# A change to a kernel

A Trainium2 kernel in raw Bass. Each change is traced through the code before it is run; then its result is given, and at the end why.

## The inputs

From the reference program:

~~~python
D_MODEL = 1024
BATCH = 1
SEQ = 512
DEPTH = 1
CHUNK = 64
MIX_WIDTH = D_MODEL
M_HEADS = 4
M_HEAD_DIM = 128
M_WIDTH = M_HEADS * M_HEAD_DIM
CONV_WIDTH = 4
A_HEADS = 4
A_HEAD_DIM = 128
A_WIDTH = A_HEADS * A_HEAD_DIM
IDX_HEADS = 4
IDX_DIM = 64
TOPK_KEYS_MAX = 256
Q_BLOCK = 128
ROPE_THETA = 500000.0
ROPE_FRACTION_DIV = 4
N_EXPERTS = 64
N_GROUPS = 8
TOPK_GROUPS = 4
TOPK_EXPERTS = 8
D_EXPERT = 256
D_SHARED = 256
ROUTE_SCALE = 2.5
EXPERT_BLOCK = 512
NORM_EPS = 1e-6
STAB_INIT = -1e30
SPLIT_SIZES = (M_WIDTH, M_WIDTH, M_WIDTH, M_WIDTH, M_HEADS, M_HEADS, A_WIDTH, A_HEAD_DIM, A_HEAD_DIM, IDX_HEADS * IDX_DIM, IDX_DIM, IDX_HEADS)
IN_DIM = 4 * M_WIDTH + 2 * M_HEADS + A_WIDTH + 2 * A_HEAD_DIM + IDX_HEADS * IDX_DIM + IDX_DIM + IDX_HEADS
kernel_name = "hymba_mlstm_dsa_moe_block"
_drawn_inputs = setup_inputs
def setup_inputs(seed: int = 0) -> dict:
    key = jax.random.key(seed)
    ks = jax.random.split(key, 32)
    L, D = DEPTH, D_MODEL
    def nrm(k, shape, scale):
        return jax.random.normal(k, shape, jnp.float32) * scale
    def gain(k, shape):
        return 1.0 + 0.02 * jax.random.normal(k, shape, jnp.float32)
    return {
        "x": nrm(ks[0], (BATCH, SEQ, D), 1.0),
        "c": nrm(ks[1], (BATCH, D), 1.0),
        "w_ada": nrm(ks[2], (L, D, 6 * D), 0.3 * D ** -0.5),
        "b_ada": nrm(ks[3], (L, 6 * D), 0.02),
        "g_mix_pre": gain(ks[4], (L, D)),
        "g_mix_post": gain(ks[5], (L, D)),
        "g_ffn_pre": gain(ks[6], (L, D)),
        "g_ffn_post": gain(ks[7], (L, D)),
        "w_in": nrm(ks[8], (L, D, IN_DIM), D ** -0.5),
        "conv_w": nrm(ks[9], (L, CONV_WIDTH, 2 * M_WIDTH), CONV_WIDTH ** -0.5),
        "conv_b": nrm(ks[10], (L, 2 * M_WIDTH), 0.02),
        "b_igate": nrm(ks[11], (L, M_HEADS), 0.1),
        "b_fgate": jnp.linspace(3.0, 6.0, M_HEADS, dtype=jnp.float32)[None, :] + nrm(ks[12], (L, M_HEADS), 0.02),
        "g_mlstm_head": gain(ks[13], (L, M_WIDTH)),
        "g_idx_k": gain(ks[14], (L, IDX_DIM)),
        "b_idx_k": nrm(ks[15], (L, IDX_DIM), 0.02),
        "w_out": nrm(ks[16], (L, MIX_WIDTH, D), MIX_WIDTH ** -0.5),
        "w_router": nrm(ks[17], (L, D, N_EXPERTS), D ** -0.5),
        "b_router": nrm(ks[18], (L, N_EXPERTS), 0.01),
        "w_exp_gate": nrm(ks[19], (L, N_EXPERTS, D, D_EXPERT), D ** -0.5),
        "w_exp_up": nrm(ks[20], (L, N_EXPERTS, D, D_EXPERT), D ** -0.5),
        "w_exp_down": nrm(ks[21], (L, N_EXPERTS, D_EXPERT, D), D_EXPERT ** -0.5),
        "w_sh_gate": nrm(ks[22], (L, D, D_SHARED), D ** -0.5),
        "w_sh_up": nrm(ks[23], (L, D, D_SHARED), D ** -0.5),
        "w_sh_down": nrm(ks[24], (L, D_SHARED, D), D_SHARED ** -0.5),
    }
def setup_inputs(seed=0):
    import zlib
    import numpy as np
    out = dict(_drawn_inputs(seed))
    spreads = {}
    factors = {'g_mix_pre': 4.184,
     'g_mix_post': 6.293,
     'g_ffn_pre': 2.804,
     'g_ffn_post': 8.0,
     'conv_b': 8.0,
     'b_igate': 8.0,
     'g_mlstm_head': 7.945,
     'g_idx_k': 6.413,
     'b_idx_k': 6.936}
    for name, (base, spread) in spreads.items():
        noise = np.random.default_rng([zlib.crc32(name.encode()), seed]).standard_normal(out[name].shape)
        drawn = base * np.exp(spread * noise) if base else spread * noise
        out[name] = __import__('jax').numpy.asarray(drawn.astype(out[name].dtype))
    for name, factor in factors.items():
        out[name] = (out[name] * factor).astype(out[name].dtype)
    return out
~~~

## The kernel

This version passes the check below. Parts that the changes do not touch are left out, as marked.

~~~python
from contextlib import ExitStack
import numpy as np
import concourse.bass as bass
from concourse import mybir
F32 = mybir.dt.float32
FR = mybir.dt.float32r
BF16 = mybir.dt.bfloat16
I32 = mybir.dt.int32
ALU = mybir.AluOpType
ACT = mybir.ActivationFunctionType
AX = mybir.AxisListType
P = 128
SEQ = 512
D = 1024
NT = SEQ // P
# ... lines 16 to 19 left out
IH = 4
# ... lines 21 to 36 left out
MAX_EXTRA = SEQ * 8 // CAP
STEPS = (SEQ - 1) // CAP
MEAN = SEQ * 8 // E_N
# ... lines 40 to 49 left out
IK0 = IQ0 + IH * IDIM
IW0 = IK0 + IDIM
NAT_W = IW0 + IH
# ... lines 53 to 70 left out
def constants():
# ... lines 72 to 84 left out
    k[:, K_PADROW] = SEQ + 1 + i
    k[:, K_PART] = i
    for half, at_cos, at_sin in ((ROT_A, K_COSA, K_SINA), (ROT_I, K_COSI, K_SINI)):
        inv = np.exp(-np.log(np.float32(THETA)) * np.arange(half, dtype=np.float32) * np.float32(1.0 / half))
        ang = np.arange(SEQ, dtype=np.float32)[:, None] * inv.astype(np.float32)[None, :]
# ... lines 90 to 92 left out
def set_cap(n):
# ... lines 94 to 96 left out
    MAX_EXTRA = SEQ * 8 // CAP
    STEPS = (SEQ - 1) // CAP
# ... lines 99 to 101 left out
        self.eng, self.sem, self.n = eng, sem, 0
# ... lines 103 to 105 left out
        self.eng.wait_ge(self.sem, self.n)
SLOTS = 4
SLOT_W = 2176
NAT_PIECES = [(1852, 272), (1586, 266), (1320, 266), (1056, 264), (792, 264), (528, 264), (264, 264), (0, 264)]
QK_PIECES = 4
ADA = [("ada", s, q) for s in range(2) for q in range(4)]
ROWS = [("row", s, q) for s in range(2, 5) for q in range(4)]
LAST_ROW = [("last", 5, q) for q in range(4)]
ITEMS = [("nat", n, 0) for n in range(5)] + [("qk", n, 0) for n in range(QK_PIECES)] + [("nat", n, 0) for n in range(5, 8)]
STREAM = (ADA + ITEMS[0:2] + ROWS[0:2] + ITEMS[2:3] + ROWS[2:5] + ITEMS[3:5] + ROWS[5:7] + ITEMS[5:8]
          + LAST_ROW[0:1] + ITEMS[8:9] + LAST_ROW[1:2] + ITEMS[9:10] + LAST_ROW[2:3] + ITEMS[10:] + LAST_ROW[3:4]
          + ROWS[7:])
def stage_in(nc, A, G):
    with ExitStack() as own:
        def sb(name, shape, dt=F32):
            return own.enter_context(nc.sbuf_tensor(name, shape, dt))
        G.used, held = [], G.held[0]
        def sem(name):
            G.used.append(held.enter_context(nc.semaphore("in_" + name)))
            return G.used[-1]
        k, nat, qkc, rows, maskb, cols, ps = G.k, G.nat, G.qkc, G.rows, G.maskb, G.cols, G.ps
        ident = k[:, K_ID:K_ID + P]
        free = G.side[:, :]
        stage = free[:, 0:SLOTS * SLOT_W].rearrange("p (s n) -> p s n", s=SLOTS)
        tmp = free[:, SLOTS * SLOT_W:SLOTS * SLOT_W + 1024].rearrange("p (b n) -> p b n", b=2)
        work = free[:, SLOTS * SLOT_W + 1024:SLOTS * SLOT_W + 1536]
        x_in = G.main[:, 0:NT * D].rearrange("p (i d) -> p i d", i=NT)
        hf = G.main[:, 0:KC * SEQ].rearrange("p (c t) -> p c t", c=KC)
        xn = G.main[:, G.QKC:G.QKC + NT * D].rearrange("p (i d) -> p i d", i=NT)
        acc = maskb[:, :, :].rearrange("p i t -> p (i t)").rearrange("p (s n) -> p s n", s=2)
        hhi = sb("hT_hi", [P, KC, SEQ], FR)
        hlo = sb("hT_lo", [P, KC, SEQ], FR)
        whi = sb("w_hi", [P, 2, SLOT_W], FR)
        wlo = sb("w_lo", [P, 2, SLOT_W], FR)
        flat = G.xt[:, :, :].rearrange("p i d -> p (i d)")
        RAW = 4 * (SEQ + CONV - 1)
        raw = flat[:, 0:RAW].rearrange("p (b n) -> p b n", b=4)
        ropet = flat[:, RAW:RAW + 4 * NT * HEADS * ROT_A].rearrange("p (n i h d) -> p n i h d", n=4, i=NT, h=HEADS)
        ikT = flat[0:IDIM, 3200:3200 + SEQ]
        lnb = flat[:, 3712:3712 + NT * IDIM].rearrange("p (i d) -> p i d", i=NT)
        cT = sb("cT", [P, KC])
        cs = sb("cs", [P, KC])
        gpre = sb("gpre", [P, KC])
        bcol = sb("bcol", [P, 2, KC])
        modA = sb("modA", [P, KC])
        modB = sb("modB", [P, KC])
        colrows = sb("colrows", [44, P])
        gik = sb("gik", [P, IDIM])
        bik = sb("bik", [P, IDIM])
        ss = sb("ss", [P, 4 * NT])
        rs = sb("rs", [P, 4 * NT])
        iqT = raw[0:IDIM, :, CONV - 1:]
        iwS = flat[:, 3104:3104 + NT * IH].rearrange("p (i h) -> p i h", i=NT)
        relu = tmp
        top8 = flat[:, 3136:3144]
        s_in = sem("small")
        s_c = sem("c_landed")
        s_bias = sem("biases_landed")
        s_x = sem("x")
        landed = [sem(f"piece_landed{i}") for i in range(SLOTS)]
        s_ada_used = sem("ada_piece_used")
        s_row_used = sem("row_piece_used")
        s_last_used = sem("last_row_piece_used")
        s_scaled = sem("last_row_piece_scaled")
        dch, ach, pch = sem("dve_chain"), sem("act_chain"), sem("pool_chain")
        s_silu = sem("c_silu")
        s_ssq = sem("x_squares")
        s_ms = sem("x_mean_square")
        s_rt = sem("x_root")
        s_xn = sem("x_normed")
        s_cols = sem("cols_transposed")
        s_colsd = sem("cols_copied")
        s_mod = sem("mod_columns")
        s_modd = sem("mod_ready")
        s_xT = sem("x_transposed")
        s_hf = sem("h_modulated")
        s_hhi = sem("h_hi")
        s_hlo = sem("h_lo")
        s_whi = sem("w_hi_ready")
        s_wlo = sem("w_lo_ready")
# ... lines 186 to 191 stand in the diff
        s_ln = sem("ik_normed")
        s_lnr = sem("ik_root")
        s_rope = sem("indexer_rotated")
        s_iT = sem("indexer_transposed")
        s_iTd = sem("indexer_T_copied")
        s_rel = sem("indexer_products")
        s_relu = sem("indexer_relu")
        s_sc = sem("indexer_summed")
        s_iw = sem("indexer_weights")
        first, n_out = [], 0
        for kind, _, _ in ITEMS:
            first.append(n_out)
            n_out += NT if kind == "nat" else 2
        QK_FIRST = first[5]
        IDX_DONE = first[2]
        freed, count = [], {"ada": 0, "row": 0, "last": 0}
        for piece in STREAM:
            if piece[0] in count:
                count[piece[0]] += 1
                freed.append(({"row": s_row_used, "ada": s_ada_used, "last": s_last_used}[piece[0]], count[piece[0]]))
            else:
                freed.append((s_wlo, ITEMS.index(piece) + 1))
        place = {piece: n for n, piece in enumerate(STREAM)}
        def arrived(eng, piece):
            n = place[piece]
            eng.wait_ge(landed[n % SLOTS], 16 * (n // SLOTS + 1))
            return n % SLOTS
        def width(piece):
            return NAT_PIECES[piece[1]][1] if piece[0] == "nat" else 256
        block = own.enter_context(nc.Block())
        @block.sync
        def _(sp):
            sp.dma_start(cT[:, :], A["c"].rearrange("a (p c) -> (a p) c", c=KC)).then_inc(s_c, 16)
            w_ada = A["w_ada"][0].rearrange("(p c) n -> p c n", c=KC)
            w_in = A["w_in"][0].rearrange("(p c) n -> p c n", c=KC)
            for n, piece in enumerate(STREAM):
                kind, a, b = piece
                if n >= SLOTS:
                    sp.wait_ge(*freed[n - SLOTS])
                if kind in ("ada", "row", "last"):
                    dst = stage[:, n % SLOTS, 0:2 * D].rearrange("p (c n) -> p c n", c=2)
                    src = w_ada[:, 2 * b:2 * b + 2, a * D:(a + 1) * D]
                else:
                    w = width(piece)
                    c0 = a * 256 if kind == "qk" else QK_W + NAT_PIECES[a][0]
                    dst = stage[:, n % SLOTS, 0:KC * w].rearrange("p (c n) -> p c n", c=KC)
                    src = w_in[:, :, c0:c0 + w]
                sp.dma_start(dst, src).then_inc(landed[n % SLOTS], 16)
                if n == 1:
                    sp.dma_start(x_in, A["x"][0].rearrange("(i p) d -> p i d", p=P)).then_inc(s_x, 16)
        @block.gpsimd
        def _(pool):
            step = Chain(pool, pch)
            nc.gpsimd.memset(rows[:, :, :], 0.0).then_inc(s_zero, 1)
            nc.gpsimd.memset(raw[:, :, 0:CONV - 1], 0.0).then_inc(s_zero, 1)
            def low_part(m):
                n = KC * width(ITEMS[m])
                pool.wait_ge(s_whi, m + 1)
                nc.gpsimd.tensor_tensor(wlo[:, m % 2, 0:n], stage[:, place[ITEMS[m]] % SLOTS, 0:n],
                                        whi[:, m % 2, 0:n].bitcast(F32), ALU.subtract).then_inc(s_wlo, 1)
            def rope(at, heads, dim, half, cos_at, sin_at, last):
                v = nat[:, :, at:at + heads * dim].rearrange("p i (h d) -> p i h d", h=heads)
                x1, x2 = v[:, :, :, 0:half], v[:, :, :, half:2 * half]
                def table(c):
                    t = k[:, c:c + NT * half].rearrange("p (i o d) -> p i o d", i=NT, o=1)
                    return t.broadcast_to([P, NT, heads, half])
                t = [ropet[:, n, :, 0:heads, 0:half] for n in range(4)]
                nc.gpsimd.tensor_tensor(t[0], x1, table(cos_at), ALU.mult)
                nc.gpsimd.tensor_tensor(t[1], x2, table(sin_at), ALU.mult)
                nc.gpsimd.tensor_tensor(t[2], x2, table(cos_at), ALU.mult)
                step(nc.gpsimd.tensor_tensor(t[3], x1, table(sin_at), ALU.mult))
                nc.gpsimd.tensor_tensor(x1, t[0], t[1], ALU.subtract)
                ins = nc.gpsimd.tensor_tensor(x2, t[2], t[3], ALU.add)
                step(ins) if last is None else ins.then_inc(last, 1)
            for m in range(3):
                low_part(m)
            pool.wait_ge(s_in, 16 * 8)
            pool.wait_ge(s_natd, IDX_DONE)
            nc.gpsimd.tensor_scalar(iwS[:, :, :], nat[:, :, IW0:IW0 + IH], (IH ** -0.5) * (IDIM ** -0.5), None,
                                    ALU.mult).then_inc(s_iw, 1)
            rope(IQ0, IH, IDIM, ROT_I, K_COSI, K_SINI, None)
# ... lines 273 to 277 left out
            pool.wait_ge(s_natd, first[5])
# ... lines 279 to 285 left out
                    slot = place[LAST_ROW[m - 7]] % SLOTS
                    for c in range(2):
                        ins = nc.gpsimd.tensor_tensor(rows[:, 3, :], rows[:, 3, :], stage[:, slot, c * D:(c + 1) * D], ALU.add)
                        if c == 0:
                            step(ins)
                        else:
                            ins.then_inc(s_last_used, 1)
                    pool.wait_ge(s_last_used, m - 6)
        @block.scalar
        def _(act):
            step = Chain(act, ach)
            act.dma_start(k[:, :], A["consts"]).then_inc(s_in, 16)
            act.dma_start(gpre[:, :], A["g_mix_pre"].rearrange("a (p c) -> (a p) c", c=KC)).then_inc(s_in, 16)
            act.dma_start(bcol[:, :, :], A["b_ada"][0, 0:2 * D].rearrange("(s p c) -> p s c", s=2, c=KC)).then_inc(s_in, 16)
            act.dma_start(colrows[0:32, :], A["conv_w"][0].rearrange("j (n p) -> (j n) p", p=P)).then_inc(s_in, 16)
            act.dma_start(colrows[32:40, :], A["conv_b"][0].rearrange("(n p) -> n p", p=P)).then_inc(s_in, 16)
            act.dma_start(colrows[40:44, :], A["g_mlstm_head"][0].rearrange("(n p) -> n p", p=P)).then_inc(s_in, 16)
            act.dma_start(gik[:, :], A["g_idx_k"].broadcast_to([P, IDIM])).then_inc(s_in, 16)
            act.dma_start(bik[:, :], A["b_idx_k"].broadcast_to([P, IDIM])).then_inc(s_in, 16)
            act.dma_start(G.gb[:, 0:1], A["b_igate"].rearrange("a h -> h a")).then_inc(s_bias, 16)
            act.dma_start(G.gb[:, 1:2], A["b_fgate"].rearrange("a h -> h a")).then_inc(s_bias, 16)
            act.wait_ge(s_zero, 1)
            act.dma_start(rows[0:1, :, :], A["b_ada"][:, 2 * D:6 * D].rearrange("a (s d) -> a s d", s=4)).then_inc(s_bias, 16)
            act.wait_ge(s_c, 16)
            nc.scalar.activation(cs[:, :], cT[:, :], ACT.Silu).then_inc(s_silu, 1)
            act.wait_ge(s_x, 16)
            for i in range(NT):
                nc.scalar.activation(xn[:, i, :], x_in[:, i, :], ACT.Square, accum_out=ss[:, i:i + 1]).then_inc(s_ssq, 1)
            act.wait_ge(s_ms, 1)
            step(nc.scalar.activation(rs[:, 0:NT], ss[:, NT:2 * NT], ACT.Sqrt))
            nc.scalar.activation(rs[:, NT:2 * NT], rs[:, 0:NT], ACT.Copy).then_inc(s_rt, 1)
            act.wait_ge(s_xn, 1)
            for i in range(NT):
                nc.scalar.activation(xn[:, i, :], x_in[:, i, :], ACT.Copy, scale=rs[:, i:i + 1]).then_inc(s_xn, 1)
            def high_part(m):
                n = KC * width(ITEMS[m])
                slot = arrived(act, ITEMS[m])
                if m >= 2:
                    act.wait_ge(s_nat, first[m - 1])
                nc.scalar.activation(whi[:, m % 2, 0:n], stage[:, slot, 0:n], ACT.Copy).then_inc(s_whi, 1)
            high_part(0)
            act.wait_ge(s_modd, 1)
            for c in range(KC):
                act.wait_ge(s_xT, c + 1)
                nc.scalar.activation(hf[:, c, :], ps[:, c, :], ACT.Identity, bias=modB[:, c:c + 1],
                                     scale=modA[:, c:c + 1]).then_inc(s_hf, 1)
            high_part(1)
            def copy_nat(m):
                c0, w = NAT_PIECES[ITEMS[m][1]]
                for i in range(NT):
                    n = first[m] + i
                    act.wait_ge(s_nat, n + 1)
                    nc.scalar.activation(nat[:, i, c0:c0 + w], ps[:, n % 4, 0:w], ACT.Copy).then_inc(s_natd, 1)
            copy_nat(0)
            high_part(2)
            copy_nat(1)
            high_part(3)
            act.wait_ge(s_lnv, 1)
            nc.scalar.activation(rs[:, NT:2 * NT], ss[:, 2 * NT:3 * NT], ACT.Sqrt).then_inc(s_lnr, 1)
            copy_nat(2)
            for t in range(NT):
                act.wait_ge(s_iT, t + 1)
                nc.scalar.activation(iqT[:, :, t * P:(t + 1) * P],
                                     ps[0:IDIM, 4 + t % 2, :].rearrange("p (h t) -> p h t", h=IH), ACT.Copy).then_inc(s_iTd, 1)
            act.wait_ge(s_iT, NT + 1)
            nc.scalar.activation(ikT[:, :], ps[0:IDIM, 6, :], ACT.Copy).then_inc(s_iTd, 1)
            high_part(4)
            for i in range(1, NT):
                for h in range(IH):
                    u = (i - 1) * IH + h
                    act.wait_ge(s_rel, u + 1)
                    if u >= 2:
                        act.wait_ge(s_sc, u - 1)
                    w = P * (i + 1)
                    nc.scalar.activation(relu[:, u % 2, 0:w], ps[:, 4 + u % 4, 0:w], ACT.Relu).then_inc(s_relu, 1)
            copy_nat(3)
            high_part(5)
            copy_nat(4)
            high_part(6)
            def silu_qk(c):
# ... lines 366 to 371 stand in the diff
                n = QK_FIRST + c
                act.wait_ge(s_nat, n + 1)
# ... lines 374 to 379 stand in the diff
                    slot = arrived(act, LAST_ROW[q])
                    for b in range(2):
                        w = stage[:, slot, b * D:(b + 1) * D]
                        ins = nc.scalar.activation(w, w, ACT.Copy, scale=cs[:, 2 * q + b:2 * q + b + 1])
# ... lines 384 to 394 stand in the diff
        def _(dve):
            step = Chain(dve, dch)
            def modulation(piece, dst, s_done, n):
                _, s, q = piece
                slot = arrived(dve, piece)
                for c in range(2):
                    w, by = stage[:, slot, c * D:(c + 1) * D], cs[:, 2 * q + c:2 * q + c + 1]
                    if piece == ("ada", s, 0) and c == 0:
                        ins = nc.vector.tensor_scalar(dst, w, by, None, ALU.mult)
                    else:
                        ins = nc.vector.scalar_tensor_tensor(dst, w, by, dst, ALU.mult, ALU.add)
                    if c == 0:
                        step(ins)
                    else:
                        ins.then_inc(s_done, 1)
                dve.wait_ge(s_done, n + 1)
            dve.wait_ge(s_silu, 1)
            for n, piece in enumerate(ADA):
                modulation(piece, acc[:, piece[1], :], s_ada_used, n)
                if n == 3:
                    dve.wait_ge(s_cols, 1)
                    nc.vector.tensor_copy(cols[:, 0:44], ps[:, 6, 0:44]).then_inc(s_colsd, 1)
                    dve.wait_ge(s_ssq, NT)
                    nc.vector.tensor_scalar(ss[:, NT:2 * NT], ss[:, 0:NT], 1.0 / D, EPS, ALU.mult, ALU.add).then_inc(s_ms, 1)
                    dve.wait_ge(s_rt, 1)
                    nc.vector.reciprocal(rs[:, 0:NT], rs[:, NT:2 * NT]).then_inc(s_xn, 1)
            dve.wait_ge(s_mod, 1)
            step(nc.vector.tensor_tensor(modB[:, :], ps[:, 7, 0:KC], bcol[:, 0, :], ALU.add))
            step(nc.vector.scalar_tensor_tensor(modA[:, :], ps[:, 7, KC:2 * KC], 1.0, bcol[:, 1, :], ALU.add, ALU.add))
            nc.vector.tensor_tensor(modA[:, :], modA[:, :], gpre[:, :], ALU.mult).then_inc(s_modd, 1)
            for c in range(KC):
                dve.wait_ge(s_hf, c + 1)
                nc.vector.tensor_copy(hhi[:, c, :], hf[:, c, :]).then_inc(s_hhi, 1)
            for c in range(KC):
                dve.wait_ge(s_hhi, c + 1)
                nc.vector.tensor_tensor(hlo[:, c, :], hf[:, c, :], hhi[:, c, :].bitcast(F32), ALU.subtract).then_inc(s_hlo, 1)
            dve.wait_ge(s_bias, 48)
            for n, piece in enumerate(ROWS[0:5]):
                modulation(piece, rows[:, piece[1] - 2, :], s_row_used, n)
            dve.wait_ge(s_natd, IDX_DONE)
            ik = nat[:, :, IK0:IK0 + IDIM]
            mean = rs[:, 3 * NT:4 * NT]
            def wide(ap):
                return ap.rearrange("p (i o) -> p i o", o=1).broadcast_to([P, NT, IDIM])
            step(nc.vector.tensor_reduce(mean, ik, AX.X, ALU.add))
            step(nc.vector.tensor_scalar(mean, mean, 1.0 / IDIM, None, ALU.mult))
            step(nc.vector.tensor_tensor(lnb[:, :, :], ik, wide(mean), ALU.subtract))
            sq = work[:, 0:NT * IDIM].rearrange("p (i d) -> p i d", i=NT)
            step(nc.vector.tensor_tensor(sq, lnb[:, :, :], lnb[:, :, :], ALU.mult))
            step(nc.vector.tensor_reduce(ss[:, 3 * NT:4 * NT], sq, AX.X, ALU.add))
            nc.vector.tensor_scalar(ss[:, 2 * NT:3 * NT], ss[:, 3 * NT:4 * NT], 1.0 / IDIM, EPS, ALU.mult, ALU.add).then_inc(s_lnv, 1)
            dve.wait_ge(s_lnr, 1)
            step(nc.vector.reciprocal(rs[:, 2 * NT:3 * NT], rs[:, NT:2 * NT]))
            step(nc.vector.tensor_tensor(lnb[:, :, :], lnb[:, :, :], wide(rs[:, 2 * NT:3 * NT]), ALU.mult))
            gk = gik[:, :].rearrange("p (o d) -> p o d", o=1).broadcast_to([P, NT, IDIM])
            bk = bik[:, :].rearrange("p (o d) -> p o d", o=1).broadcast_to([P, NT, IDIM])
            step(nc.vector.tensor_tensor(lnb[:, :, :], lnb[:, :, :], gk, ALU.mult))
            nc.vector.tensor_tensor(ik, lnb[:, :, :], bk, ALU.add).then_inc(s_ln, 1)
            for n, piece in enumerate(ROWS[5:7]):
                modulation(piece, rows[:, piece[1] - 2, :], s_row_used, 5 + n)
            dve.wait_ge(s_iw, 1)
            for i in range(1, NT):
                w = P * (i + 1)
                sc = maskb[:, i, 0:w]
                for h in range(IH):
                    u = (i - 1) * IH + h
                    dve.wait_ge(s_relu, u + 1)
                    if h:
                        dve.wait_ge(s_sc, u)
                        nc.vector.scalar_tensor_tensor(sc, relu[:, u % 2, 0:w], iwS[:, i, h:h + 1], sc,
                                                       ALU.mult, ALU.add).then_inc(s_sc, 1)
# ... lines 466 to 477 stand in the diff
                    if j < CONV - 1:
                        step(ins)
                    else:
                        ins.then_inc(s_conv, 1)
            conv_at = {(2, 12): 0, (3, 0): 1, (3, 3): 2, (3, 5): 3, (3, 8): 4, (3, 10): 5, (3, 13): 6, (3, 15): 7}
            dve.wait_ge(s_sc, (NT - 1) * IH)
            for i in range(1, NT):
                w = P * (i + 1)
                sc, wk = maskb[:, i, 0:w], work[:, 0:w]
                step(nc.vector.memset(sc[0:CHUNK, w - CHUNK:w], FMASK))
                for r in range(TOPK // 8):
                    if (i, r) in conv_at:
                        conv(conv_at[i, r])
                    src = sc if r == 0 else wk
                    step(nc.vector.max(top8[:, :], src))
                    step(nc.vector.match_replace(wk, top8[:, :], src, FMIN))
                step(nc.vector.tensor_tensor(wk, wk, sc, ALU.is_equal))
                step(nc.vector.tensor_scalar(sc, wk, NEG, None, ALU.mult))
            nc.vector.tensor_copy(maskb[:, 0, 0:P], k[:, K_CAUSAL:K_CAUSAL + P])
            for n, piece in enumerate(ROWS[7:12]):
                modulation(piece, rows[:, piece[1] - 2, :], s_row_used, 7 + n)
        @block.tensor
        def _(pe):
            pe.wait_ge(s_in, 16 * 8)
            nc.tensor.transpose(ps[:, 6, 0:44], colrows[:, :], ident[0:44, 0:44]).then_inc(s_cols, 1)
            def sum_modulation(s):
                for c in range(KC):
                    ins = nc.tensor.matmul(ps[:, 7, s * KC + c:s * KC + c + 1], acc[:, s, c:D:KC], k[:, K_ONES:K_ONES + 1],
                                           start=True, stop=True)
                if s:
                    ins.then_inc(s_mod, 1)
            pe.wait_ge(s_ada_used, len(ADA) // 2)
            sum_modulation(0)
            pe.wait_ge(s_xn, NT + 1)
            pe.wait_ge(s_colsd, 1)
            for c in range(KC - 1):
                for i in range(NT):
                    ins = nc.tensor.transpose(ps[:, c, i * P:(i + 1) * P], xn[:, i, c:D:KC], ident)
                ins.then_inc(s_xT, 1)
            pe.wait_ge(s_ada_used, len(ADA))
            sum_modulation(1)
            pe.wait_ge(s_modd, 1)
            for i in range(NT):
                ins = nc.tensor.transpose(ps[:, KC - 1, i * P:(i + 1) * P], xn[:, i, KC - 1:D:KC], ident)
            ins.then_inc(s_xT, 1)
            PARTS = ((hhi, whi), (hlo, whi), (hhi, wlo))
            def project(m):
                kind, a, _ = ITEMS[m]
                w = width(ITEMS[m])
                pe.wait_ge(s_whi, m + 1)
                if m == 0:
                    for j, (hp, wp) in enumerate(PARTS):
                        wt = wp[:, 0, 0:KC * w].rearrange("p (c n) -> p c n", c=KC)
                        for i in range(NT):
                            for c in range(KC):
                                if i == 0:
                                    pe.wait_ge((s_hhi, s_hlo, s_wlo)[j], (c + 1, c + 1, 1)[j])
                                ins = nc.tensor.matmul(ps[:, i, 0:w], hp[:, c, i * P:(i + 1) * P], wt[:, c, :],
                                                       start=j == 0 and c == 0, stop=j == 2 and c == KC - 1)
                            if j == 2:
                                ins.then_inc(s_nat, 1)
                    return
                pe.wait_ge(s_wlo, m + 1)
                for i in range(NT if kind == "nat" else 2):
                    n = first[m] + i
                    if n >= 4:
                        pe.wait_ge(s_natd, n - 3)
                    for j, (hp, wp) in enumerate(PARTS):
                        wt = wp[:, m % 2, 0:KC * w].rearrange("p (c n) -> p c n", c=KC)
                        for c in range(KC):
                            lhsT = hp[:, c, i * P:(i + 1) * P] if kind == "nat" else wt[:, c, i * P:(i + 1) * P]
                            rhs = wt[:, c, :] if kind == "nat" else hp[:, c, :]
                            ins = nc.tensor.matmul(ps[:, n % 4, 0:w if kind == "nat" else SEQ], lhsT, rhs,
                                                   start=j == 0 and c == 0, stop=j == 2 and c == KC - 1)
                    ins.then_inc(s_nat, 1)
            pe.wait_ge(s_hf, KC)
            project(0)
            project(1)
            project(2)
            pe.wait_ge(s_rope, 1)
            for i in range(NT):
                if i >= 2:
                    pe.wait_ge(s_iTd, i - 1)
                for h in range(IH):
# ... lines 562 to 568 left out
            for i in range(1, NT):
                for h in range(IH):
                    u = (i - 1) * IH + h
# ... lines 572 to 577 left out
def stage_attention(nc, A, G):
    with ExitStack() as own:
# ... lines 580 to 582 left out
        def sem(name):
            G.used.append(held.enter_context(nc.semaphore("att_" + name)))
            return G.used[-1]
        k, nat, qkc, rows, maskb, cols, ps = G.k, G.nat, G.qkc, G.rows, G.maskb, G.cols, G.ps
# ... lines 587 to 600 left out
        ga = sb("gate_a", [HEADS, SEQ])
        gf = sb("gate_f", [HEADS, SEQ])
        gt = sb("gate_t", [HEADS, SEQ])
# ... lines 604 to 668 left out
        def _(act):
            step = Chain(act, ach)
            for h in range(HEADS + 1):
                act.wait_ge(s_qT, h + 1)
                at = AQ0 + h * DH
                nc.scalar.activation(nat[:, :, at:at + DH], ps[:, 2 + h, :].rearrange("p (i t) -> p i t", i=NT),
                                     ACT.Copy).then_inc(s_qTd, 1)
            act.wait_ge(s_absf, 1)
            step(nc.scalar.activation(gt[:, :], gt[:, :], ACT.Exp, scale=-1.0))
            nc.scalar.activation(gt[:, :], gt[:, :], ACT.Ln, bias=1.0).then_inc(s_lse, 1)
            act.wait_ge(s_em, 1)
            nc.scalar.activation(gt[:, :], gt[:, :], ACT.Exp, scale=-1.0).then_inc(s_emd, 1)
# ... lines 681 to 689 left out
            for h in range(HEADS):
# ... lines 691 to 693 left out
                for j in range(NT):
                    w = SEQ - P * j
                    bias = aN[:, 0, j, h:h + 1]
                    ins = nc.scalar.activation(dm[:, h % 2, TRI[j]:TRI[j] + P], md[:, NT * (h % 2) + j, :], ACT.Exp, bias=bias)
                    if w > P:
                        ins = nc.scalar.activation(dm[:, h % 2, TRI[j] + P:TRI[j] + w], ps[:, h % 2, P * (j + 1):SEQ],
# ... lines 700 to 709 left out
            def exp_unit(u):
# ... lines 711 to 714 left out
                nc.scalar.activation(pr[:, u % 3, 0:w], lg[:, u % 2, 0:w], ACT.Exp, bias=nm[:, u % 2:u % 2 + 1], scale=SCALE,
                                     accum_out=rsum[:, u % 2:u % 2 + 1]).then_inc(s_ex, 1)
            def copy_pT(u):
# ... lines 718 to 721 left out
                nc.scalar.activation(prT[:, u % 2, 0:w], ps[:, 3 + u % 3, 0:w], ACT.Copy).then_inc(s_pTd, 1)
# ... lines 723 to 728 left out
        def _(dve):
# ... lines 730 to 752 left out
            one = k[0:HEADS, K_ONES:K_ONES + 1].broadcast_to([HEADS, SEQ])
# ... lines 754 to 768 left out
            def weigh(h):
                for j in range(NT):
                    u, w = NT * h + j, SEQ - P * j
# ... lines 772 to 812 left out
            def mask_unit(u):
# ... lines 814 to 818 left out
                nc.vector.tensor_tensor_reduce(out=lg[:, u % 2, 0:w], in0=ps[:, u % 3, 0:w], in1=maskb[:, i, 0:w], scale=1.0,
# ... lines 820 to 833 left out
            def copy_head(h):
                dve.wait_ge(s_hT, h + 1)
                nc.vector.tensor_scalar(catT[:, h, :], ps[:, 7, :], cols[:, 40 + h:41 + h], None, ALU.mult).then_inc(s_hTd, 1)
# ... lines 837 to 849 left out
        def _(pe):
# ... lines 851 to 880 left out
            def scores(h):
                if h == 0:
                    pe.wait_ge(s_rowd, 8)
                for j in range(NT):
# ... lines 885 to 887 left out
                    nc.tensor.matmul(ps[:, 2 + u % 2, 0:SEQ - P * j], qkc[:, HEADS + h, j * P:(j + 1) * P], qkc[:, h, j * P:SEQ],
# ... lines 889 to 956 left out
def stage_route(nc, A, G):
    with ExitStack() as own:
# ... lines 959 to 961 left out
        def sem(name):
            return own.enter_context(nc.semaphore("route_" + name))
# ... lines 964 to 976 left out
        tmp = G.arena[:, 4608:5632]
# ... lines 978 to 1048 left out
        def _(act):
            def squares(i, n):
# ... lines 1051 to 1058 left out
                nc.scalar.activation(tmp.rearrange("p (a b) -> p a b", a=2), src, ACT.Square,
# ... lines 1060 to 1062 left out
            def copy_h2T(i):
                act.wait_ge(s_h2T, 2 * i + 2)
                nc.scalar.activation(h2T[:, 4:8, i * P:(i + 1) * P], ps[:, 2 * i + 1, :].rearrange("p (c t) -> p c t", c=4),
                                     ACT.Copy).then_inc(s_h2Td, 1)
# ... lines 1067 to 1078 left out
        def _(dve):
# ... lines 1080 to 1089 left out
            for i in range(NT):
                root(i, 0)
                nc.vector.scalar_tensor_tensor(tmp, ps[:, 2 * i:2 * i + 2, :].rearrange("p a b -> p (a b)"), rt[:, i, 0:1],
# ... lines 1093 to 1096 left out
                nc.vector.tensor_tensor(xt[:, i, :], xt[:, i, :], tmp, ALU.add).then_inc(s_x2, 1)
# ... lines 1098 to 1177 left out
        def _(pe):
# ... lines 1179 to 1196 left out
            def shared(f, m, t0, t1):
# ... lines 1198 to 1200 left out
                if m == 1 and t1 == SEQ:
# ... lines 1202 to 1227 left out
            for m in range(2):
                shared(0, m, (NT - 1) * P, SEQ)
            shared(1, 0, 0, SEQ)
            places()
            shared(1, 1, 0, SEQ)
# ... lines 1233 to 1238 left out
def stage_experts(nc, A, G):
    with ExitStack() as own:
        def sb(name, shape, dt=F32):
            return own.enter_context(nc.sbuf_tensor(name, shape, dt))
        def sem(name):
            return own.enter_context(nc.semaphore(name))
# ... lines 1245 to 1274 left out
        def gather_rows(pool, slot, n, rows=CAP):
            return pool.indirect_dma_start(out=xg[0:rows, slot, :], out_offset=None, in_=G.h2_rows,
                                           in_offset=bass.IndirectOffsetOnAxis(ap=sidx[0:rows, n:n + 1], axis=0),
                                           bounds_check=SEQ - 1, oob_is_err=False)
# ... lines 1279 to 1281 left out
        with ExitStack() as inner:
# ... lines 1283 to 1304 left out
            s_sc = isem("scattered")
# ... lines 1306 to 1322 left out
                def step(t, n, ahead):
                    e = RING * t + n
                    if ahead(RING):
                        sp.wait_ge(s_wlo, 2 * e + 2)
                        load_gate_up(sp, RING * t + (n + RING), n, s_wgu[n])
                    if ahead(2):
                        sp.wait_ge(s_dn, e + 1)
                        load_down(sp, RING * t + (n + 2), n % 2, s_wd[n % 2])
                turns(sp, step)
            @block.gpsimd
            def _(pool):
                nc.gpsimd.memset(xg[:, :, :], 0.0).then_inc(s_zero, 1)
                for n in range(2):
                    pool.dma_start(G.y_rows[SEQ + n * 64:SEQ + (n + 1) * 64, :], G.xt[0:64, 0, :]).then_inc(s_sc, 16)
# ... lines 1337 to 1352 left out
                def count_of(e):
                    return pool.value_load(G.count_tab[0:1, bass.ds(e, 1)], min_val=0, max_val=SEQ)
                def step(t, n, ahead):
                    e = RING * t + n
                    if ahead(3):
                        pool.wait_ge(s_idx, e + 4)
                        pool.wait_ge(s_xp, e + 2)
                        pool.sem_inc(s_passed, 1)
                        count = count_of(e + 3)
                        by_size(count, SIZES, lambda rows: gather_rows(pool, (n + 3) % 2, (n + 3) % RING, rows).then_inc(s_g[(n + 3) % 2], 16))
                    pool.wait_ge(s_ya, e + 2)
                    pool.wait_ge(s_yd, e + 2)
                    pool.wait_ge(s_sidx, e + 2)
                    pool.wait_ge(s_sc, 16 * e + 32)
                    pool.sem_inc(s_passed, 1)
                    count = count_of(e)
                    by_size(count, SIZES, lambda rows: add_rows(pool, n % 2, rows).then_inc(s_sc, 16))
                turns(pool, step)
                pool.wait_ge(s_sc, 16 * E_N + 32)
            @block.scalar
            def _(act):
                def high_half(t, n, half):
# ... lines 1375 to 1378 left out
                    nc.scalar.activation(whi[:, half], wgu[n % RING][:, :, HALF * half:HALF * (half + 1), :]
                                         .rearrange("p m c f -> p c m f"), ACT.Copy).then_inc(s_whi, 1)
                def x_high(t, n):
# ... lines 1382 to 1385 left out
                    nc.scalar.activation(xhi[:, :, :], ps[:, 0:2, :].rearrange("p b (c t) -> p (b c) t", t=P)[:, :, 0:CAP],
                                         ACT.Copy).then_inc(s_xhi, 1)
# ... lines 1388 to 1394 left out
                def store_shared(i):
                    act.wait_ge(s_sdn, i + 1)
                    nc.scalar.activation(ysh[i].rearrange("p (a b) -> p a b", a=2), ps[:, 4 + 2 * (i % 2):6 + 2 * (i % 2), :],
                                         ACT.Copy).then_inc(s_sdc, 1)
# ... lines 1399 to 1411 left out
                def step(t, n, ahead):
                    e = RING * t + n
                    if ahead(2):
                        high_half(t, n + 2, 0)
                    if ahead(1):
                        silu(t, n + 1)
                    if ahead(2):
                        x_high(t, n + 2)
                        high_half(t, n + 2, 1)
                    act.wait_ge(s_dn, e + 1)
                    act.wait_ge(s_sc, 16 * e + 16)
                    nc.scalar.activation(yb[:, n % 2, 0:512], ps[0:CAP, 4, :], ACT.Copy,
                                         scale=found[:, n, 1:2]).then_inc(s_ya, 1)
                turns(act, step)
            @block.vector
            def _(dve):
# ... lines 1428 to 1475 left out
                def step(t, n, ahead):
                    e = RING * t + n
                    if ahead(2):
                        low_half(t, n + 2, 0)
                    if ahead(3):
                        dve.wait_ge(s_ya, e + 1)
                        dve.wait_ge(s_yd, e + 1)
                        dve.wait_ge(s_sidx, e + 1)
                        read_found(RING * t + (n + 3), (n + 3) % RING)
                    if ahead(1):
                        multiply(RING * t + (n + 1), (n + 1) % 2)
                    if ahead(2):
                        x_low(RING * t + (n + 2))
                        low_half(t, n + 2, 1)
                    if ahead(4):
                        build_pick(RING * t + (n + 4), n % 2)
                    dve.wait_ge(s_dn, e + 1)
                    dve.wait_ge(s_sc, 16 * e + 16)
                    nc.vector.tensor_copy(sidx2[:, n % 2:n % 2 + 1], sidx[:, n:n + 1]).then_inc(s_sidx, 1)
                    nc.vector.tensor_scalar(yb[:, n % 2, 512:D], ps[0:CAP, 5, :], found[:, n, 1:2], None, ALU.mult).then_inc(s_yd, 1)
                    if ahead(1):
                        copy_uT(RING * t + (n + 1), (n + 1) % 2)
# ... lines 1498 to 1548 left out
                def step(t, n, ahead):
                    e = RING * t + n
                    if ahead(1):
                        pe.wait_ge(s_uTd, e + 1)
                        gate_up(RING * t + (n + 1), (n + 1) % 2)
                    if ahead(3):
                        pe.wait_ge(s_idx, e + 2)
                        find(RING * t + (n + 3), (n + 3) % 2)
                    if ahead(2):
                        transpose_x(t, n + 2)
                    pe.wait_ge(s_wd[n % 2], 16 * ((RING // 2) * t + (n // 2 + 1)))
                    pe.wait_ge(s_uTd, e + 2)
                    pe.wait_ge(s_ya, e + 1)
                    pe.wait_ge(s_yd, e + 1)
                    for half in range(2):
                        for f in range(FC):
                            ins = nc.tensor.matmul(ps[0:CAP, 4 + half, :], uT[:, n % 2, f, :],
                                                   wd[n % 2][:, f, 512 * half:512 * (half + 1)], start=f == 0, stop=f == FC - 1)
                    ins.then_inc(s_dn, 1)
                    if ahead(1):
                        transpose_u(RING * t + (n + 1), (n + 1) % 2)
                turns(pe, step)
        with ExitStack() as inner:
# ... lines 1572 to 1581 left out
            s_ya, s_yd, s_sc = isem("x_y_low_ready"), isem("x_y_high_ready"), isem("x_scattered")
# ... lines 1583 to 1602 left out
            def _(pool):
                def body(j):
# ... lines 1605 to 1610 left out
                    pool.indirect_dma_start(out=G.y_rows, out_offset=bass.IndirectOffsetOnAxis(ap=sidx[:, 0:1], axis=0),
                                            in_=yb[:, 0, :], in_offset=None, compute_op=ALU.add).then_inc(s_sc, 16)
                    pool.wait_ge(s_sc, 16 * j + 16)
# ... lines 1614 to 1617 left out
            def _(act):
                def body(j):
                    act.wait_ge(s_xp, j + 1)
                    nc.scalar.activation(xT[:, 0, 4:8, 0:CAP], ps[:, 1, :].rearrange("p (c t) -> p c t", c=4)[:, :, 0:CAP],
                                         ACT.Copy).then_inc(s_xa, 1)
# ... lines 1623 to 1626 left out
                    nc.scalar.activation(yb[:, 0, 0:512], ps[0:CAP, 4, :], ACT.Copy, scale=found[:, 0, 1:2]).then_inc(s_ya, 1)
# ... lines 1628 to 1688 left out
        def sem(name):
            return own.enter_context(nc.semaphore(name))
# ... lines 1691 to 1736 left out
def build(nc, A, out, last=9, dump=None):
    with ExitStack() as ctx:
# ... lines 1739 to 1744 left out
        G.cols = sb("cols", [P, 44])
        G.rows = sb("rows", [P, 4, D])
        G.maskb = sb("maskb", [P, NT, SEQ])
# ... lines 1748 to 1759 left out
        G.h2_rows = nc.dram_tensor("h2_rows", (SEQ, D), F32, kind="Internal").ap()
        G.y_rows = nc.dram_tensor("y_rows", (SEQ + P, D), F32, kind="Internal").ap()
        G.out = out
        G.QKC = NT * NAT_W
        G.main = sb("main", [P, G.QKC + 2 * HEADS * SEQ])
        G.side = sb("side", [P, 10240])
# ... lines 1766 to 1775 left out
        with ExitStack() as middle:
            G.arena = middle.enter_context(nc.sbuf_tensor("arena", [P, 6144], F32))
            G.catT = middle.enter_context(nc.sbuf_tensor("catT", [P, 2 * HEADS, SEQ], F32))
# ... lines 1779 to 1808 left out
def kernel(**inputs):
# ... lines 1810 to 1815 left out
    out = nc.dram_tensor("out_y", (1, SEQ, D), F32, kind="ExternalOutput").ap()
    build(nc, A, out)
    return run_bass_kernel_spmd(nc, [arrays], core_ids=[0]).results[0]["out_y"]
~~~

## The check

Each version is built for the chip and then run in the instruction-level simulator with its race detector on. The run must end, and the outputs must be finite and agree with the reference within bounds. A version can fail by a data race, a semaphore race, a deadlock, NaN or inf, wrong values, a read of memory that it has not written, or a refusal by the build. The simulator fills memory that was never written with NaN and refuses most reads of bytes that still belong to an earlier tile.

## Change 1, to the kernel above

~~~diff
--- before.py
+++ after.py
@@ -186,6 +186,7 @@
         s_nat = sem("projected")
         s_natd = sem("projection_copied")
         s_conv = sem("conv_done")
+        s_tap = sem("conv_first_tap")
         s_qk = sem("qk_activated")
         s_zero = sem("conv_pad_zero")
         s_lnv = sem("ik_variance")
@@ -366,6 +367,11 @@
                 act.wait_ge(s_conv, c + 1)
                 nc.scalar.activation(qkc[:, c, :], tmp[:, c % 2, :], ACT.Silu,
                                      bias=cols[:, 32 + c:33 + c]).then_inc(s_qk, 1)
+            def first_tap(c):
+                act.wait_ge(s_natd, QK_FIRST + c + 1)
+                if c >= 2:
+                    act.wait_ge(s_qk, c - 1)
+                nc.scalar.activation(tmp[:, c % 2, :], raw[:, c % 4, 0:SEQ], ACT.Copy, scale=cols[:, c:c + 1]).then_inc(s_tap, 1)
             act.wait_ge(s_zero, 2)
             act.wait_ge(s_colsd, 1)
             for c in range(2 * HEADS):
@@ -374,6 +380,8 @@
                 if c >= 4:
                     act.wait_ge(s_conv, c - 3)
                 nc.scalar.activation(raw[:, c % 4, CONV - 1:], ps[:, n % 4, :], ACT.Copy).then_inc(s_natd, 1)
+                if c < 2:
+                    first_tap(c)
                 if c % 2:
                     high_part(7 + c // 2)
                     q = c // 2
@@ -384,11 +392,15 @@
                     ins.then_inc(s_scaled, 1)
                 if c >= 4:
                     silu_qk(c - 4)
+                    first_tap(c - 2)
             copy_nat(9)
             high_part(11)
-            for c in range(4, 8):
+            for c in range(4, 6):
                 silu_qk(c)
+                first_tap(c + 2)
+            silu_qk(6)
             copy_nat(10)
+            silu_qk(7)
             copy_nat(11)
             act.wait_ge(s_natd, n_out)
         @block.vector
@@ -466,12 +478,9 @@
                     else:
                         nc.vector.tensor_scalar(sc, relu[:, u % 2, 0:w], iwS[:, i, h:h + 1], None, ALU.mult).then_inc(s_sc, 1)
             def conv(c):
-                dve.wait_ge(s_natd, QK_FIRST + c + 1)
-                if c >= 2:
-                    dve.wait_ge(s_qk, c - 1)
+                dve.wait_ge(s_tap, c + 1)
                 o = tmp[:, c % 2, :]
                 r = raw[:, c % 4, :]
-                step(nc.vector.tensor_scalar(o, r[:, 0:SEQ], cols[:, c:c + 1], None, ALU.mult))
                 for j in range(1, CONV):
                     w = cols[:, 8 * j + c:8 * j + c + 1]
                     ins = nc.vector.scalar_tensor_tensor(o, r[:, j:j + SEQ], w, o, ALU.mult, ALU.add)
~~~

### Trace

1. The diff, hunk by hunk.
- Hunk 1 adds semaphore `s_tap`.
- Hunk 2 adds `first_tap(c)` on ScalarE: waits on `s_natd` and `s_qk`, reads `raw[:, c % 4, 0:SEQ]` and `cols[:, c:c + 1]`, writes `tmp[:, c % 2, :]`, increments `s_tap`.
- Hunk 3 calls `first_tap(0)` and `first_tap(1)` directly after the `raw` copy in the `c` loop.
- Hunk 4 calls `first_tap(c - 2)` after `silu_qk(c - 4)`, and reorders the tail: `silu_qk(4)`, `first_tap(6)`, `silu_qk(5)`, `first_tap(7)`, `silu_qk(6)`, `copy_nat(10)`, `silu_qk(7)`, `copy_nat(11)`.
- Hunk 5 removes from VectorE's `conv` the waits on `s_natd` and `s_qk` and the first-tap `tensor_scalar`, and adds `dve.wait_ge(s_tap, c + 1)`.

2. Constants. `ITEMS` is 5 nat, 4 qk, 3 nat, so `first` = 0, 4, 8, 12, 16, 20, 22, 24, 26, 28, 32, 36; `QK_FIRST` = 20, `n_out` = 40. `tmp` is 1024 columns split with `b=2`, shape [128, 2, 512]. The new activation takes SBUF fp32 in and out, 512 elements each, with a `[128, 1]` pointer scale; the Trainium skill, ScalarE: Activation LUTs, allows per-partition pointer scales. Legal. `s_tap` is incremented in the order c = 0, 1, 2 … 7, all on ScalarE, so count `c + 1` names tap c uniquely.

3. Read of `raw` and `cols` by `first_tap`. The copy into `raw[:, c % 4, CONV - 1:]` increments `s_natd` to `QK_FIRST + c + 1`: 21 for c = 0, 28 for c = 7. `first_tap` waits for exactly that value, so the same-engine read after write is closed. The pad columns are covered by `act.wait_ge(s_zero, 2)` and `cols` by `act.wait_ge(s_colsd, 1)`, both before the loop. Is slot `raw[c % 4]` still chunk c? `first_tap(2)` runs at c = 4, after the copy into slot 0, reading slot 2; `first_tap(5)` runs at c = 7 reading slot 1, written at c = 5; `first_tap(6)` and `(7)` read slots 2 and 3, last written at c = 6, 7. Each holds the right chunk. The overwrite of slot 2 at c = 6 waits `s_conv >= 3`, and `conv(2)` follows tap 2 through `s_tap`.

4. Removed VectorE waits. `conv(c)` lost `s_natd >= 21 + c` and `s_qk >= c - 1`. Both now stand in `first_tap(c)` before the instruction that increments `s_tap`, and `conv(c)` waits on `s_tap >= c + 1`. Its read of `raw` and its read and write of `o` are ordered through that chain. The removed `step` is replaced by the same wait.

5. Reuse of `tmp[c % 2]` for c >= 2. `first_tap(2)` waits `s_qk >= 1`, the completion of `silu_qk(0)`, which reads `tmp[:, 0, :]` and waited `s_conv >= 1`. `first_tap(7)` waits `s_qk >= 6`, given by `silu_qk(5)` issued just before it. Earlier readers and writers of the slot are finished in every trip from 2 to 7.

6. Deadlock. At c = 4 ScalarE waits `s_conv >= 1`; `conv(0)` needs `s_tap >= 1`, issued at c = 0. At c = 5 `s_conv >= 2` needs tap 1, issued at c = 1. At c = 6 `s_conv >= 3` needs tap 2, issued at c = 4. At c = 7 `s_conv >= 4` needs tap 3, issued at c = 5. In the tail `silu_qk(4)` needs tap 4 (c = 6), `silu_qk(6)` needs tap 6, issued after `silu_qk(4)`. `silu_qk(7)` after `copy_nat(10)` only delays it; `copy_nat(10)` needs `project(10)`, whose `high_part(10)` was issued at c = 7. No cycle appears in the printed lines.

7. First use of `tmp` by taps 0 and 1. `relu = tmp`, so the indexer uses the same bytes. ScalarE writes `relu[:, u % 2, 0:w]` for u = 0 … 11, and VectorE reads it in `scalar_tensor_tensor(sc, relu[:, u % 2, 0:w], ...)`, incrementing `s_sc` to u + 1. The last two reads are u = 10 (slot 0, w = 512) and u = 11 (slot 1, w = 512). Before the change the first write after them was VectorE's own `tensor_scalar` in `conv(0)`, which came after `dve.wait_ge(s_sc, (NT - 1) * IH)`, that is `s_sc >= 12`. Now the first write is on ScalarE. Does ScalarE learn that reads 10 and 11 are done? Its highest wait on `s_sc` is `act.wait_ge(s_sc, u - 1)` at u = 11, value 10, which covers u = 0 … 9 only. `first_tap(0)` and `first_tap(1)` skip the `s_qk` wait (`c >= 2` is false) and wait only on `s_natd`, which ScalarE itself increments.

8. An indirect order for step 7? Between the last relu and `first_tap(0)` ScalarE runs `copy_nat(3)`, `high_part(5)`, `copy_nat(4)`, `high_part(6)` and the copy at c = 0. Their waits are `s_nat` up to 21, `landed`, `s_zero`, `s_colsd`.
- `s_colsd` is incremented by VectorE long before the indexer.
- `s_nat`: `project(m)` waits on `s_whi`, `s_wlo`, `s_natd`, none incremented by VectorE. The TensorE waits in the indexer loop are in lines 572 to 577, left out. With banks `4 + u % 4` freed by ScalarE's relu, and product u = 11 needed before relu 11, that loop cannot wait for `s_sc` 11 or 12 ahead of its last product.
- `landed`: `STREAM` positions are ADA 0–7, ITEMS 0, 1 at 8, 9, ROWS 0, 1 at 10, 11, ITEM 2 at 12, ROWS 2–4 at 13–15, ITEMS 3, 4 at 16, 17, ROWS 5, 6 at 18, 19, ITEMS 5–7 at 20–22. ITEM 6 (n = 21) waits `freed[17]`, `s_wlo >= 5`. ITEM 7 (n = 22) waits `freed[18]`, `s_row_used >= 6`; the piece at 23 waits `s_row_used >= 7`. VectorE issues `ROWS[5:7]` before `dve.wait_ge(s_iw, 1)` and the `sc` loop, so these counts say nothing about reads 10 and 11.
- GpSimd waits, printed ones, are `s_whi`, `s_in`, `s_natd`, `s_last_used`; lines 273 to 277 and 279 to 285 are left out. In VectorE's order the next increments after the `sc` loop are `dch`, `s_conv` and `s_row_used >= 8`, and `s_conv` now depends on the tap itself.
So the write `tmp[:, 0, :]` in `first_tap(0)` is unordered with VectorE's read at u = 10, and `tmp[:, 1, :]` in `first_tap(1)` with the read at u = 11. The Trainium skill, Trainium Architecture — The Big Picture, states that engines run independently and are ordered only by semaphores.

9. Forecast. Steps 2 to 6 close. Step 7 leaves a write after read across engines on `tmp`, alias `relu`, with no semaphore chain in the printed lines. In time VectorE probably finishes read 11 well before the tap, since whole projections lie between, so values may stay right; the missing order exists on every schedule, and the race detector should report it at `first_tap(0)`. A data race is expected first.

Verdict before the run: it fails with a data race (chance of passing: 10 in 100).

### Result

The version failed with a data race.

~~~text
RaceCondition: Single-core race (core 0)
WRITE(side) without proper synchronization with prior op READ(side) which is DVE instruction #73, but this WRITE is only synchronized with DVE instructions through #72.
Prior Instruction I-643 : DVE TensorScalarPtr wait:S[in_indexer_summed]>=10 out=[dt.float32@maskb_set+1536:[[2048, 128], [1, 512]]] in=[dt.float32@side_set+8704:[[10240, 128], [1, 512]], dt.float32@xt_set+3118:[[4096, 128], [1, 1]], dt.float32@maskb_set+1536:[[2048, 128], [1, 512]]] op0=AluOpType.mult reverse0=False op1=AluOpType.add reverse1=False apply_transpose=False is_tensor_scalar_addr=False is_scalar_tensor_tensor=True is_tensor_tensor_scan=False negate_second_output=False  update:S[in_indexer_summed]++1
Current Instruction I-363 : ACT Activation wait:S[in_projection_copied]>=21 out=[dt.float32@side_set+8704:[[10240, 128], [1, 512]]] in=[dt.float32@xt_set:[[4096, 128], [1, 512]], 0, dt.float32@cols_set:[[44, 128], [1, 1]], 0] func=ActivationFunctionType.Copy  update:S[in_conv_first_tap]++1
~~~

## Trying a fix

Step 7 found this fault. The WRITE, I-363, is `first_tap(0)` with `s_natd` at 21; the READ, I-643, is u = 10 in slot 0, and DVE is ordered only through #72. Taps 0 and 1 need `s_sc` at 12, which also covers u = 11.

~~~diff
--- before.py
+++ after.py
@@ -372,4 +372,6 @@
                 if c >= 2:
                     act.wait_ge(s_qk, c - 1)
+                else:
+                    act.wait_ge(s_sc, (NT - 1) * IH)
                 nc.scalar.activation(tmp[:, c % 2, :], raw[:, c % 4, 0:SEQ], ACT.Copy, scale=cols[:, c:c + 1]).then_inc(s_tap, 1)
             act.wait_ge(s_zero, 2)
~~~

Count 12 of `s_sc` is raised by the read at u = 11, so both `relu` slots are free before taps 0 and 1. The new risk is a deadlock, but the VectorE sums need relus issued earlier, `s_iw` and `ROWS` pieces freed by earlier counts, none of them behind the tap. Later taps follow through `s_qk` and `s_conv`. A hidden second fault in left-out lines is the remaining doubt. Chance of passing: 93 in 100.

The patched version passed the check.

The run confirms that ordering taps 0 and 1 after the indexer sums clears the race and brings no deadlock; no chip ran it. It is a cure that keeps the whole change. "Taps 0 and 1 need `s_sc` at 12" is loose for tap 0: the read at u = 10 raises `s_sc` to 11, which is enough there. With the wait for 12, tap 0 also waits for the sum at u = 11, which reads the other slot.

## Why change 1 failed

The rule, from the Trainium skill, Trainium Architecture — The Big Picture: engines are ordered only by semaphores. Before the change, the first write after the indexer's reads was VectorE's own `tensor_scalar` in `conv(0)`, behind `dve.wait_ge(s_sc, (NT - 1) * IH)`; moving it to ScalarE left that wait behind. A chip has the same hazard: a late VectorE read would take tap values into `maskb`, though the projections in between likely hide it (not run).

The trace in hindsight. Step 7 decided it: it holds, and the message names its first pair. Two statements in step 8 are false, though its conclusion holds. A TensorE wait for `s_sc` 11 ahead of product u = 11 would close no cycle, since read 10 needs only relu 10; only a wait for 12 is impossible there. And `project(0)` does wait on counts that VectorE raises, `s_hhi` and `s_hlo`, but these come long before the indexer reads. Step 8 rested on left-out TensorE and GpSimd lines; the message settles that no indirect chain covers read 10. The second race of step 8, `first_tap(1)` against read 11, was not reported; the patched version closes it with the same wait of 12. That version also ran to the end in the simulator, agreeing with step 6.

To carry over. When a write moves to another engine, list every alias of its destination bytes and check that the new engine is ordered, by its own wait or through a chain of semaphores, after the last reads and writes under every name, including the first trips where a `c >= 2` guard skips the usual wait.
